# A change to a kernel

A Trainium2 kernel in Tile. Each change is traced through the code before it is run; then its result is given, and at the end why.

## The inputs

From the reference program:

~~~python
D_MODEL = 1024
BATCH = 1
SEQ = 256
DEPTH = 2
CHUNK = 64
N_MIXERS = 2
D_FF = 2816
S5_WIDTH = D_MODEL
S5_GROUP_CH = 16
S5_GROUPS = S5_WIDTH // S5_GROUP_CH
S5_STATE = 64
DT_MIN = 0.001
DT_MAX = 0.1
GMLP_BLOCK = 128
GMLP_WIDTH = D_MODEL
GMLP_HEADS = 8
GMLP_HEAD_CH = GMLP_WIDTH // GMLP_HEADS
DN_ALPHA = (2.0 * DEPTH) ** 0.25
DN_BETA = (8.0 * DEPTH) ** -0.25
LN_EPS = 1e-5
N_S5_LAYERS = (DEPTH + 1) // 2
N_GMLP_LAYERS = DEPTH // 2
kernel_name = "hybrid_s5_gmlp_macaron_deepnorm"
~~~

The reference program's inputs, by name, type and shape:

~~~text
x: float32 [1, 256, 1024]
ln_g: float32 [2, 3, 1024]
ln_b: float32 [2, 3, 1024]
ffn_w_in: float32 [2, 2, 1024, 5632]
ffn_w_out: float32 [2, 2, 2816, 1024]
s5_w_in: float32 [1, 1024, 1024]
s5_a_re: float32 [1, 64, 64]
s5_a_im: float32 [1, 64, 64]
s5_log_dt: float32 [1, 64]
s5_b_re: float32 [1, 64, 64, 16]
s5_b_im: float32 [1, 64, 64, 16]
s5_c_re: float32 [1, 64, 16, 64]
s5_c_im: float32 [1, 64, 16, 64]
s5_d: float32 [1, 1024]
s5_w_glu: float32 [1, 1024, 1024]
s5_b_glu: float32 [1, 1024]
s5_w_out: float32 [1, 1024, 1024]
g_w_in: float32 [1, 1024, 2048]
g_b_in: float32 [1, 2048]
g_ln_g: float32 [1, 1024]
g_ln_b: float32 [1, 1024]
g_w_s: float32 [1, 8, 128, 128]
g_b_s: float32 [1, 8, 128]
g_w_out: float32 [1, 1024, 1024]
~~~

## The kernel

This version passes the check below. Parts that the changes do not touch are left out, as marked.

~~~python
import math
from contextlib import ExitStack
import concourse.bass as bass
import concourse.tile as tile
from concourse import mybir
from concourse.masks import make_identity
from concourse._compat import with_exitstack
F32 = mybir.dt.float32
F32R = mybir.dt.float32r
I32 = mybir.dt.int32
AF = mybir.ActivationFunctionType
ALU = mybir.AluOpType
PSUM = bass.MemoryType.PSUM
P = 128
D = 1024
KD = D // P
SEQ = 256
DFF = 2816
FC = 256
NCH = DFF // FC
ALPHA = math.sqrt(2.0)
EPS = 1e-5
HEADS = 8
PAIRS = 32
CT = 8
T = 4
NS = SEQ // T
TWO_PI = (6.28125, 0.0019350051879882812, 3.019916050561733e-07)
LN2 = (0.693359375, -2.12194440e-4)
ROUND = 1.5 * 2.0 ** 23
SUB = 2048
SUBS = (("ffn", 0, 0), ("s5", 0, 1), ("ffn", 0, 2), ("ffn", 1, 0), ("gmlp", 1, 1), ("ffn", 1, 2))
# ... lines 33 to 39 stand in the diff
        self.specs, self.raws, self.parts = [], {}, {}
# ... lines 41 to 46 stand in the diff
    def load(self):
        i = self.n_loaded
        raw = self.raw_pool.tile([P, SUB], F32, tag="raw", name=f"raw{i}")
        for dst, src in self.specs[i]:
            self.nc.sync.dma_start(out=dst(raw), in_=src)
        self.raws[i] = raw
        self.n_loaded += 1
    def next_block(self):
        i = self.n_split
        if i == self.n_loaded:
            self.load()
        raw = self.raws.pop(i)
        hi = self.split_pool.tile([P, SUB], F32R, tag="hi", name=f"hi{i}")
        lo = self.split_pool.tile([P, SUB], F32R, tag="lo", name=f"lo{i}")
        self.parts[i] = (hi, lo)
        self.n_split += 1
        return raw, hi, lo
    def split(self, pieces=1, eng=None):
        nc = self.nc
        eng = eng or [nc.vector]
        raw, hi, lo = self.next_block()
        w = SUB // pieces
        for p in range(pieces):
            s = slice(p * w, (p + 1) * w)
            nc.scalar.copy(hi[:, s], raw[:, s])
            eng[p % len(eng)].tensor_tensor(lo[:, s], raw[:, s], hi[:, s].bitcast(F32), op=ALU.subtract)
    def split_pieces(self, n):
        nc = self.nc
        raw, hi, lo = self.next_block()
        def piece(p):
            s = slice(p * SUB // n, (p + 1) * SUB // n)
            nc.scalar.copy(hi[:, s], raw[:, s])
            nc.vector.tensor_tensor(lo[:, s], raw[:, s], hi[:, s].bitcast(F32), op=ALU.subtract)
        return piece
    def split_slowly(self):
        nc = self.nc
        raw, hi, lo = self.next_block()
        nc.scalar.copy(hi, raw)
        def rest(p):
            s = slice(p, p + SUB // 2)
# ... lines 87 to 89 left out
        return [lambda p=p: rest(p) for p in (0, SUB // 2)]
    def fill(self):
        end = len(self.specs) if self.limit is None else self.limit
        while self.n_loaded < end and self.n_loaded - self.n_split < N_RAW:
            self.load()
    def tick(self, n=1, pieces=1, eng=None):
# ... lines 96 to 99 left out
        if self.background:
            self.background.pop(0)()
# ... lines 102 to 106 left out
    def done(self, i):
        self.parts.pop(i)
        self.n_done += 1
@with_exitstack
def hybrid(ctx: ExitStack, tc: tile.TileContext, a: dict, out: bass.AP, subs=SUBS):
    nc = tc.nc
    pool = lambda name, bufs, **kw: ctx.enter_context(tc.tile_pool(name=name, bufs=bufs, **kw))
# ... lines 114 to 119 left out
    ln_p = pool("ln", 1)
# ... lines 121 to 132 left out
    ws = Stream(nc, raw_p, split_p)
    def transpose_split(src, hi, lo, n, perm=False):
        ps = mm_p.tile([P, 512], F32, tag="mm", name="tps")
        for j in range(n):
            nc.tensor.transpose(ps[:, j * P:(j + 1) * P], src[:, j * P:(j + 1) * P], ident)
        v = ps[:, :n * P].rearrange("p (n t) -> p n t", n=n)
        if perm:
            v = v.rearrange("p n (k t) -> p n t k", t=T)
            hi, lo = (x.rearrange("p n (t k) -> p n t k", t=T) for x in (hi, lo))
        nc.scalar.copy(hi, v)
# ... lines 143 to 156 left out
    def load_ln(li, si, eng):
        g = ln_p.tile([P, D], F32, tag="gam", name="gam")
        b = ln_p.tile([P, D], F32, tag="bet", name="bet")
# ... lines 160 to 162 left out
    def rstd_of(mv, eps):
        rstd = st_p.tile([P, 2], F32, tag="rstd", name="rstd")
        nc.gpsimd.tensor_scalar(rstd[:, 0:1], mv[:, 1:2], eps, 1.0, op0=ALU.add, op1=ALU.mult)
        nc.gpsimd.tensor_tensor(rstd[:, 1:2], rstd[:, 0:1], mhalf, op=ALU.pow)
        return rstd[:, 1:2]
    def normalize(dst, src, mv, rstd, g, b):
        for n in range(2):
            s = slice(512 * n, 512 * n + 512)
            nc.vector.scalar_tensor_tensor(src[:, s], in0=src[:, s], scalar=mv[:, 0:1], in1=g[:, s], op0=ALU.subtract, op1=ALU.mult)
        for n in range(2):
            s = slice(512 * n, 512 * n + 512)
            nc.vector.scalar_tensor_tensor(dst[:, s], in0=src[:, s], scalar=rstd, in1=b[:, s], op0=ALU.mult, op1=ALU.add)
    def layernorm(t, acc, gb, hscale, eps):
        r = ln_p.tile([P, D], F32, tag="r", name="r", bufs=2)
        st = st_p.tile([P, 2, 6], F32, tag="bst", name="bst")
        for n in range(2):
            s = slice(512 * n, 512 * n + 512)
            nc.vector.scalar_tensor_tensor(r[:, s], in0=h[t][:, s], scalar=hscale, in1=acc[n], op0=ALU.mult, op1=ALU.add)
# ... lines 181 to 184 left out
    def add_cols(w, col, width):
        ids = []
        for kh in range(2):
            src = w[512 * kh:512 * kh + 512, col:col + width].rearrange("(k p) n -> p k n", p=P)
            ids.append(ws.add((lambda raw: raw.rearrange("p (k n) -> p k n", k=4), src)))
        return ids
    def add_rows(w, row):
        src = w[row:row + 256, :].rearrange("(k p) n -> p k n", p=P)
        return ws.add((lambda raw: raw.rearrange("p (k n) -> p k n", k=2), src))
    def in_mm(ids, t, ps, ks):
        for k in ks:
            wh, wl = ws.get(ids[k // 4])
            s = slice(512 * (k % 4), 512 * (k % 4) + 512)
            mm3(ps, xth[t][:, k], xtl[t][:, k], wh[:, s], wl[:, s], k == 0, k == KD - 1)
    def done(ids):
        for i in ids:
            ws.done(i)
    def new_acc():
        return [acc_p.tile([P, 512], F32, tag="acc", name="acc") for _ in range(2)]
    def close(li, si, acc, blocks, mm, gb, hscale, eps, last):
        for t in range(2):
            for j, b in enumerate(blocks):
# ... lines 207 to 210 left out
                if t == 1:
                    ws.done(b)
                    if j == 0:
                        ws.tick(1, 2, [nc.gpsimd, nc.vector])
                elif j < len(blocks) - 1:
                    ws.tick()
            if t == 1 and not last:
                ws.tick(1, 2, [nc.gpsimd, nc.vector])
# ... lines 219 to 223 left out
    def plan_ffn(li, fi, fine):
        w_in, w_out = a["ffn_w_in"][li, fi], a["ffn_w_out"][li, fi]
        ids = {"in": {}, "out": {}}
        def add_in(c):
            ids["in"][c] = []
            for kh in range(2):
                parts = []
                step = 1 if fine and c == 0 else 4
                for k in range(0, 4, step):
                    row = 512 * kh + P * k
                    src = w_in[row:row + P * step, :].rearrange("(k p) (g n) -> p k g n", p=P, g=2)[:, :, :, c * FC:c * FC + FC]
                    dst = lambda raw, k=k, step=step: raw.rearrange("p (k g n) -> p k g n", k=4, g=2)[:, k:k + step]
                    if step == 1:
                        parts.append((lambda raw, dst=dst: dst(raw)[:, 0], src[:, 0]))
                    else:
                        for g in range(2):
                            parts.append((lambda raw, dst=dst, g=g: dst(raw)[:, :, g], src[:, :, g]))
                if step == 1 and kh == 0:
                    parts[2:2] = [(lambda raw: h[1], a["x"][0, P:2 * P, :])]
                ids["in"][c].append(ws.add(*parts))
        add_in(0)
        add_in(1)
        for c in range(2, NCH):
            add_in(c)
            ids["out"][c - 2] = add_rows(w_out, (c - 2) * FC)
        for c in (NCH - 2, NCH - 1):
            ids["out"][c] = add_rows(w_out, c * FC)
        return ids
    def ffn(ids, li, si, first, last):
# ... lines 253 to 259 left out
        def finish_g():
            while pend:
                c, t, g = pend.pop(0)
# ... lines 263 to 265 left out
                for m in range(2):
                    hi, lo = (new_gt(c, m)[:, j, P * t:P * t + P] for j in range(2))
                    nc.scalar.copy(hi, ps[:, m])
# ... lines 269 to 275 left out
        def step_in(c, t):
# ... lines 277 to 280 left out
            ws.tick()
# ... lines 282 to 285 left out
            ws.tick()
        def chunk_in(c):
            for m in range(2):
                ps = mm_p.tile([P, 2, SEQ], F32, tag="mm", name="ips")
                for g in range(2):
                    for k in range(KD):
                        wh, wl = ws.get(ids["in"][c][k // 4])
                        s = slice(512 * (k % 4) + FC * g + P * m, 512 * (k % 4) + FC * g + P * m + P)
                        mm3t(ps[:, g], wh[:, s], wl[:, s], k, k == 0, k == KD - 1)
                    if (m, g) == (1, 1):
                        done(ids["in"][c])
                    if g:
                        act_t(c, m, ps)
                    if (m, g) == (0, 1):
                        finish_g()
                    ws.tick()
        def act_t(c, m, ps):
            sgg = g_p.tile([P, 2, SEQ], F32, tag="sgg", name="sgg")
            sg, g = sgg[:, 0], sgg[:, 1]
            x = new_gt(c, m)
            nc.scalar.activation(sg, ps[:, 0], AF.Silu)
            nc.vector.tensor_tensor(g, ps[:, 1], sg, op=ALU.mult)
            nc.scalar.copy(x[:, 0], g)
            nc.vector.tensor_tensor(x[:, 1], g, x[:, 0].bitcast(F32), op=ALU.subtract)
        def start_in():
            ps = [mm_p.tile([P, 512], F32, tag="mm", name="ips") for _ in range(2)]
            mm = lambda t, k: in_mm(ids["in"][0], t, ps[t], [k])
            make_xt(0, parts=[0])
            split = ws.split_pieces(4)
            split(0)
            make_xt(0, parts=[1])
            mm(0, 0)
            split(1)
            make_xt(1)
            mm(0, 1)
            for k in range(2):
                mm(1, k)
            for k in range(2, 4):
# ... lines 324 to 329 stand in the diff
                for t in range(2):
                    mm(t, 4 + k)
                if k >= 2:
                    ws.tick(0)
            ws.fill()
            ws.tick(2)
            for t in range(2):
                in_act(0, t, ps[t])
            done(ids["in"][0])
        def mm_out(c, t, n, kt, ps):
            gh, gl = (gts[c, kt][:, j, P * t:P * t + P] for j in range(2))
            wh, wl = ws.get(ids["out"][c])
            s = slice(D * kt + 512 * n, D * kt + 512 * n + 512)
            mm3(ps, gh, gl, wh[:, s], wl[:, s], c == 0 and kt == 0, c == NCH - 1 and kt == 1)
        def step_out(c, t):
            if c == 0:
                acc[t] = new_acc()
            for kt in range(2):
                for n in range(2):
                    mm_out(c, t, n, kt, acc[t][n])
            if t == 1:
                ws.done(ids["out"][c])
            ws.tick()
        if first:
            start_in()
            chunk_in(1)
        else:
            step_in(0, 0)
            step_in(1, 0)
            make_xt(1)
            step_in(0, 1)
# ... lines 361 to 367 stand in the diff
                step_out(c - 2, 1)
        c0 = NCH - 3
        close(li, si, acc, [ids["out"][c] for c in range(c0, NCH)], lambda j, t, n, kt, ps: mm_out(c0 + j, t, n, kt, ps),
              gb, 2 * ALPHA, 4 * EPS, last)
    def close_mixer(ids, li, si, operand, gb, hscale, eps, last):
        def mm(j, t, n, kt, ps):
            wh, wl = ws.get(ids[j])
            k = 2 * j + kt
            s = slice(D * kt + 512 * n, D * kt + 512 * n + 512)
            mm3(ps, *operand(k, t), wh[:, s], wl[:, s], k == 0, k == KD - 1)
        acc = [new_acc(), new_acc()]
        for t in range(2):
            for n, kt in [(0, 0), (0, 1), (1, 0), (1, 1)]:
                mm(0, t, n, kt, acc[t][n])
        ws.done(ids[0])
        ws.tick()
        close(li, si, acc, ids[1:], lambda j, *args: mm(j + 1, *args), gb, hscale, eps, last)
    def plan_gmlp():
        cols = [add_cols(a["g_w_in"][0], c, 512) for c in (1024, 1536, 0, 512)]
        return cols, [add_rows(a["g_w_out"][0], 256 * b) for b in range(4)]
    def load_gmlp(pool):
        row = lambda ap: ap.broadcast_to([P, ap.shape[-1]])
        b_v = pool.tile([P, D], F32, name="b_v")
        nc.gpsimd.dma_start(out=b_v, in_=row(a["g_b_in"][0:1, D:2 * D]))
        vg = pool.tile([P, D], F32, name="vg")
        nc.gpsimd.dma_start(out=vg, in_=row(a["g_ln_g"][0:1, :]))
        vb = pool.tile([P, D], F32, name="vb")
        nc.gpsimd.dma_start(out=vb, in_=row(a["g_ln_b"][0:1, :]))
        b_u = load_column(pool, a["g_b_in"][0, 0:D], "b_u")
        b_s = pool.tile([P, HEADS, P], F32, name="b_s")
        nc.gpsimd.dma_start(out=b_s.rearrange("p h i -> p (h i)"), in_=row(a["g_b_s"].rearrange("o h i -> o (h i)")))
        w_s = pool.tile([P, HEADS, P], F32, name="w_s")
        nc.gpsimd.dma_start(out=w_s, in_=a["g_w_s"][0].rearrange("h i j -> i h j"))
        w_st = pool.tile([P, HEADS, P], F32, name="w_st")
        return b_v, vg, vb, b_u, b_s, w_s, w_st
    def prepare_gmlp(par):
        w_s, w_st = par[5:]
        for q in range(2):
# ... lines 406 to 408 left out
            nc.scalar.copy(w_st[:, 4 * q:4 * q + 4], ps.rearrange("p (h i) -> p h i", h=4))
        nc.gpsimd.memset(w_st[64:128, :, 0:64], 0.0)
    def gmlp(plan, par, pool, li, si, first, last):
        cols, rows = plan
        b_v, vg, vb, b_u, b_s, _, w_st = par
        v = [pool.tile([P, D], F32, name=f"v{t}") for t in range(2)]
        u = [pool.tile([P, SEQ], F32, name=f"u{h}") for h in range(HEADS)]
        def step_v(c, t):
            ps = mm_p.tile([P, 512], F32, tag="mm", name="zps")
            in_mm(cols[c], t, ps, range(4))
            ws.tick()
# ... lines 420 to 422 left out
            ws.tick()
            return c, t, ps
        def act_v(c, t, ps):
            z = v[t][:, 512 * c:512 * c + 512]
            nc.vector.tensor_tensor(z, ps, b_v[:, 512 * c:512 * c + 512], op=ALU.add)
            nc.scalar.activation(z, z, AF.Gelu_apprx_tanh)
        def step_u(hd):
            ids = cols[2 + hd // 4]
            ps = mm_p.tile([P, SEQ], F32, tag="mm", name="zps")
            for k in range(KD):
                wh, wl = ws.get(ids[k // 4])
# ... lines 434 to 438 left out
            ws.tick()
# ... lines 440 to 446 left out
        def spatial(hd):
# ... lines 448 to 451 left out
            for j in range(2):
                us = u[hd + j].rearrange("p (t i) -> p t i", t=2)
                x = g_p.tile([P, 2, P], F32, tag="sgg", name="x")
                nc.vector.tensor_tensor(x, ps[:, j], b_s[:, hd + j].unsqueeze(1).broadcast_to([P, 2, P]), op=ALU.add)
                nc.vector.tensor_tensor(us, us, x, op=ALU.mult)
        gated = []
        def split_g(hd):
            x = (gt_p if hd < 7 else g_p).tile([P, 2, SEQ], F32R, tag="gt" if hd < 7 else "sgg", name="gated")
            nc.scalar.copy(x[:, 0], u[hd])
# ... lines 461 to 473 left out
            if hd >= 4:
                spatial(2 * hd - 8)
                for x in range(2):
                    split_g(2 * hd - 8 + x)
        close_mixer(rows, li, si, lambda k, t: [gated[k][:, j, P * t:P * t + P] for j in range(2)], gb, ALPHA, EPS, last)
    def load_column(pool, src, name):
        t = pool.tile([P, CT], F32, name=name)
        with nc.allow_non_contiguous_dma(reason="1024 values, transposed"):
            nc.sync.dma_start(out=t, in_=src.rearrange("(j p) -> p j", p=P))
        return t
    def plan_s5():
        cols = [add_cols(a["s5_w_in"][0], c, 512) for c in (0, 512)]
        glu = [add_rows(a["s5_w_glu"][0], 256 * b) for b in range(4)]
        return cols, glu, [add_rows(a["s5_w_out"][0], 256 * b) for b in range(4)]
    def prepare_s5(sm, qp, dram):
        V, G, A = nc.vector, nc.gpsimd, nc.scalar
        MUL, ADD, SUB, MAX, MIN = ALU.mult, ALU.add, ALU.subtract, ALU.max, ALU.min
        small = lambda name: sm.tile([P, PAIRS], F32, tag="sm", name=name, bufs=8)
        both = lambda name: sm.tile([P, 2, PAIRS], F32, tag="pr", name=name, bufs=2)
        big = lambda name, shape: qp.tile(shape, F32, tag="q", name=name)
        over = lambda x, n: x.unsqueeze(len(x.shape)).broadcast_to([*x.shape, n])
        twice = lambda x: x.unsqueeze(1).broadcast_to([x.shape[0], 2, *x.shape[1:]])
        def tt(o, x, y, op, e=V):
            e.tensor_tensor(o, x, y, op=op)
            return o
        def ts(o, x, s1, op0, s2=None, op1=None, e=V):
            if op1 is None:
                s2, op1 = 1.0, MUL
            e.tensor_scalar(o, x, s1, s2, op0=op0, op1=op1)
            return o
        def stt(o, x, s, op0, y, op1):
            V.scalar_tensor_tensor(o, in0=x, scalar=s, in1=y, op0=op0, op1=op1)
            return o
# ... lines 507 to 513 stand in the diff
            tt(q, x, twice(y[:, 1]), MUL)
            tt(o[:, 0], p[:, 0], q[:, 1], SUB)
            tt(o[:, 1], p[:, 1], q[:, 0], ADD)
        def loads():
            x = val["raw"] = big("s5a", [PAIRS, 4, P])
            for j, nm in enumerate(("s5_a_re", "s5_a_im")):
                G.dma_start(out=x[:, j], in_=a[nm][0].rearrange("(q g) p -> q (g p)", g=2))
            val["dt2"] = sm.tile([PAIRS, 2], F32, name="dt2")
            G.dma_start(out=val["dt2"], in_=a["s5_log_dt"][0].rearrange("(q g) -> q g", g=2))
            for j, nm in enumerate(("s5_d", "s5_b_glu")):
                G.dma_start(out=x[CT * j:CT * j + CT, 3], in_=a[nm][0].rearrange("(j p) -> j p", p=P))
        def turn_a():
            x = val["raw"]
            A.copy(x[:, 2].rearrange("q (g p) -> q g p", g=2), over(val["dt2"], 64))
            ps = mm_p.tile([P, 512], F32, tag="mm", name="aps")
            for j in range(3):
# ... lines 530 to 535 stand in the diff
            val["ldt"] = small("ldt")
            A.copy(val["ldt"], ps[:, 2 * PAIRS:3 * PAIRS])
            dg = sm.tile([P, 2 * CT], F32, name="dg")
            res["d"], res["bg"] = dg[:, 0:CT], dg[:, CT:2 * CT]
            A.copy(res["d"], ps[:, 3 * PAIRS:3 * PAIRS + CT])
            A.mul(res["bg"], ps[:, 3 * PAIRS + CT:3 * PAIRS + 2 * CT], 0.5)
        def exp(x, name):
            v, k, r, e = small("ex"), small("ek"), small("er"), both("ee")
            o = val[name] = small(name)
            ts(v, x, -170.0, MAX, 170.0, MIN)
            ts(k, v, 1.0 / math.log(2.0), MUL, ROUND, ADD)
            ts(k, k, -ROUND, ADD)
            stt(r, k, -LN2[0], MUL, v, ADD)
            stt(r, k, -LN2[1], MUL, r, ADD)
            ts(o, r, 1.0 / 5040.0, MUL)
            for n in (720.0, 120.0, 24.0, 6.0, 2.0, 1.0):
                stt(o, o, 1.0 / n, ADD, r, MUL)
            ts(e[:, 0], k, -126.0, MAX, 127.0, MIN)
            tt(e[:, 1], k, e[:, 0], SUB)
            ts(e, e, 127.0, ADD, ROUND, ADD)
            V.tensor_scalar(e.bitcast(I32), e.bitcast(I32), 23, None, op0=ALU.logical_shift_left)
            stt(o, o, 1.0, ADD, e[:, 0], MUL)
            tt(o, o, e[:, 1], MUL)
        def angle():
            tt(val["ad"], val["aa"], twice(val["dt"]), MUL)
            th, n = val["ad"][:, 1], small("n")
            ts(n, th, 1.0 / (2.0 * math.pi), MUL, ROUND, ADD)
            ts(n, n, -ROUND, ADD)
            for part in TWO_PI:
                stt(th, n, -part, MUL, th, ADD)
            ts(th, th, 3.1415925, MIN, -3.1415925, MAX)
            z = val["zs"][0]
            A.activation(z[:, 0], th, AF.Sin, scale=0.5)
            A.activation(z[:, 1], th, AF.Sin)
        def lambdas():
            aa, z, mag, lam, l1 = val["aa"], val["zs"][0], val["mag"], val["lam"][1], val["l1"]
            tt(z[:, 0], z[:, 0], z[:, 0], MUL)
            ts(z[:, 0], z[:, 0], -2.0, MUL, 1.0, ADD)
            tt(lam, z, twice(mag), MUL)
            tt(m4, mag, mag, MUL)
            tt(m4, m4, m4, MUL)
            sq = both("sq")
            den = val["den"] = small("den")
            tt(sq, aa, aa, MUL)
            tt(den, sq[:, 0], sq[:, 1], ADD)
            V.reciprocal(den, den)
            ts(l1[:, 0], lam[:, 0], -1.0, ADD)
            V.tensor_copy(l1[:, 1], lam[:, 1])
        def coefs():
# ... lines 585 to 591 stand in the diff
            c = cf[T - 1]
            tt(c[:, 0], p[:, 0], q[:, 1], ADD)
            tt(c[:, 1], p[:, 1], q[:, 0], SUB)
            tt(c, c, twice(val["den"]), MUL)
            for t in reversed(range(T - 1)):
# ... lines 597 to 605 stand in the diff
            tt(sq, z, z, MUL, G)
            tt(o[:, 0], sq[:, 0], sq[:, 1], SUB, G)
            tt(o[:, 1], z[:, 0], z[:, 1], MUL, G)
            ts(o[:, 1], o[:, 1], 2.0, MUL, e=G)
            tt(sq, o, o, MUL, G)
            tt(s, sq[:, 0], sq[:, 1], ADD, G)
            ts(s, s, -0.5, MUL, 1.5, ADD, e=G)
            tt(o, o, twice(s), MUL, G)
        def base_table(level):
            if level == 0:
                val["base"] = ln_p.tile([P, 2, PAIRS, 16], F32, tag="gam", name="base")
                G.memset(val["base"][:, 0, :, 0:1], 1.0)
                G.memset(val["base"][:, 1, :, 0:1], 0.0)
            L, z = 1 << level, val["zs"][level + 2]
            zc, zn = (over(z[:, j], L) for j in range(2))
            c, s = (val["base"][:, j, :, 0:L] for j in range(2))
            oc, os = (val["base"][:, j, :, L:2 * L] for j in range(2))
            t = sm.tile([P, 256], F32, tag="fm", name="bt", bufs=2)[:, 0:PAIRS * L].rearrange("p (q k) -> p q k", k=L)
            tt(oc, c, zc, MUL, G)
            tt(t, s, zn, MUL, G)
            tt(oc, oc, t, SUB, G)
            tt(os, c, zn, MUL, G)
            tt(t, s, zc, MUL, G)
            tt(os, os, t, ADD, G)
        def table(r, level):
            q = slice(8 * r, 8 * r + 8)
            if level == 4:
                val["tb"] = big("tb", [P, 2, 8, NS])
                A.copy(val["tb"][:, :, :, 0:16], val["base"][:, :, q])
            L, z, tb = 1 << level, val["zs"][level + 2], val["tb"]
            x = ln_p.tile([P, 2, 2, 8, 32], F32, tag="r", name="tx", bufs=2)[:, :, :, :, 0:L]
            for j in range(2):
                tt(x[:, j], tb[:, :, :, 0:L], twice(over(z[:, j, q], L)), MUL)
            tt(tb[:, 0, :, L:2 * L], x[:, 0, 0], x[:, 1, 1], SUB)
            tt(tb[:, 1, :, L:2 * L], x[:, 0, 1], x[:, 1, 0], ADD)
            if level == 5:
# ... lines 642 to 655 stand in the diff
            G.memset(val["s"], 0.0)
        def b_rows(j, part):
# ... lines 658 to 665 stand in the diff
        def b_turn(j, part):
            w = big("w", [P, 8, P])
            V.transpose(w.rearrange("p j s -> p (j s)"), val["s"].rearrange("p j s g c -> p (j s g c)"))
            G.dma_start(out=res["rows"][2 * part:2 * part + 2, :, j].rearrange("t p q s -> p t q s"),
                        in_=w.rearrange("p (t q) s -> p t q s", t=2))
        def b_load():
# ... lines 672 to 697 stand in the diff
            src = a[("s5_c_re", "s5_c_im")[j]][0].rearrange("(r e g) c (b p) -> g b e c r p", e=2, g=2, b=2)
            for sq in range(4):
                for e in range(2):
                    r = 32 * sq + 16 * e
                    G.dma_start(out=val["cz"][r:r + 16, j], in_=src[sq // 2, sq % 2, e])
        def c_turn():
            cc = val["cc"] = big("cc", [P, 2, PAIRS, 16])
            V.transpose(cc.rearrange("p j q c -> p (j q c)"), val["cz"].rearrange("p j r c -> p (j r c)"))
            A.mul(cc[:, 1], cc[:, 1], -1.0)
# ... lines 707 to 718 stand in the diff
                G.dma_start(out=res["tc"][:, :, s:s + 128].rearrange("t p x -> p t x"),
                            in_=val["c", d, j].rearrange("p (t q) g c -> p t (q g c)", t=CT))
        def k_products(d):
            if d == 0:
                val["k"] = ln_p.tile([P, CT, 3, 32], F32, tag="bet", name="k")
            n = 2 if d == 0 else 1
            ps = mm_p.tile([P, CT, n, 32], F32, tag="mm", name="kps")
            for ct in range(CT):
                for j in range(2):
                    for q in range(4):
                        c = res["c", j] if d == 0 else val["c", d, j].rearrange("p q g c -> p q (g c)").unsqueeze(1)
# ... lines 730 to 782 stand in the diff
            while work and work[0][0] <= ticks[0] and (credit[0] > 0.0 or work[0][1] == 0):
                _, cost, f = work.pop(0)
                credit[0] -= cost
                f()
            ticks[0] += 1
            if work:
                ws.background.insert(0, tick)
        ws.background.append(tick)
        return res
    def s5(plan, res, qp, li, si, first, last):
        cols, glu, rows = plan
        V, G = nc.vector, nc.gpsimd
        MUL, ADD, SUB = ALU.mult, ALU.add, ALU.subtract
        y = [ln_p.tile([P, 4, SEQ], F32, tag="r", name="y", bufs=2) for _ in range(2)]
        uu = [qp.tile([P, 16, 2, NS // 2], F32, tag="q", name="uu") for _ in range(2)]
        w = [qp.tile([P, 2, 4, P], F32, tag="q", name="w") for _ in range(2)]
        tcs = [qp.tile([P, D], F32, tag="q", name="tc") for _ in range(2)] + [ln_p.tile([P, D], F32, tag="gam", name="tc")]
        fm = [res["sm"].tile([P, 4, NS], F32, tag="fm", name="fm", bufs=2) for _ in range(2)]
        for x in fm:
            G.memset(x[:, :, 0:1], 0.0)
        buf, pend = {}, []
        def buffers():
            buf["yps"] = [mm_p.tile([P, 512], F32, tag="mm", name="yps")[:, 0:SEQ] for _ in range(2)]
        def early_buffers():
            t = [gt_p.tile([P, 2, 4, NS], F32, tag="gt", name="rot") for _ in range(7)]
            buf.update(p=t[0:2], v=t[2], s=t[3], o=t[4:6], h=t[6],
                       pps=[mm_p.tile([P, 2, 4, NS], F32, tag="mm", name="pps") for _ in range(2)])
        def step(c, t, mid=lambda: None):
            ps = acc_p.tile([P, 512], F32, tag="acc", name="ups")
            in_mm(cols[c], t, ps, range(4))
            mid()
            in_mm(cols[c], t, ps, range(4, KD))
            ut = g_p.tile([P, 512], F32, tag="sgg", name="ut")
            nc.scalar.copy(ut, ps)
# ... lines 817 to 820 left out
        def turn_u():
            c, t, ut = pend.pop(0)
# ... lines 823 to 825 left out
            dst = y[c].rearrange("p j (t h k) -> p j t h k", t=T, h=2)[:, :, :, t]
            nc.scalar.copy(dst, ps.rearrange("p j (t k) -> p j t k", t=T))
        def load_w(ct):
            nc.sync.dma_start(out=w[ct % 2], in_=res["rows"][ct])
        def load_tc(ct):
            nc.sync.dma_start(out=tcs[ct % 3], in_=res["tc"][ct])
        def factors(ct):
            m = res["m4"][:, 4 * ct:4 * ct + 4].unsqueeze(2).broadcast_to([P, 4, NS - 1])
            nc.scalar.copy(fm[ct % 2][:, :, 1:NS], m)
# ... lines 835 to 841 left out
        def turned(dst, src, ct):
            tab = tcs[ct % 3][:, 0:512].rearrange("p (j q k) -> p j q k", j=2, q=4)
            for j in range(2):
                V.tensor_tensor(dst[j], src, tab[:, j].unsqueeze(1).broadcast_to([P, 2, 4, NS]), op=MUL)
        def sums(dst, src, ops):
            c, s = src
            for j in range(2):
                x, z = (c[:, 0], s[:, 1]) if j == 0 else (c[:, 1], s[:, 0])
                G.tensor_tensor(dst[:, j], x, z, op=ops[j])
        def scan(ct):
            f = fm[ct % 2].rearrange("p q k -> p (q k)")
            for j in range(2):
                x, z = (buf[n][:, j].rearrange("p q k -> p (q k)") for n in "sv")
                V.tensor_tensor_scan(x, f, z, 0.0, op0=MUL, op1=ADD)
        def read_out(ct):
            x = buf["h"]
            ps = buf["yps"][ct % 2].rearrange("p (t k) -> p t k", t=T)
            u = y[ct // 4][:, ct % 4].rearrange("p (t k) -> p t k", t=T)
            c2 = tcs[ct % 3][:, 512:D].rearrange("p (d j q c) -> p d j q c", d=2, j=2, q=4)
            qs = [slice(32 * q, 32 * q + 32) for q in range(4)]
            for j in range(2):
                for q in range(4):
                    nc.tensor.matmul(ps[qs[q], T - 1], res["c", j][:, 0, 4 * ct + q], x[:, j, q], start=j == 0, stop=j == 1,
                                     tile_position=(0, 32 * q))
            for d in range(T - 1):
                for q in range(4):
                    nc.tensor.matmul(ps[qs[q], d:T - 1], kd[qs[q], ct, d], u[qs[q], 0:T - 1 - d], start=d == 0, stop=False,
                                     tile_position=(32 * q, 32 * q))
            for t in range(T - 1):
                for j in range(2):
                    for q in range(4):
                        c = res["c", j][:, 1, 4 * ct + q] if t == 0 else c2[:, t - 1, j, q]
                        nc.tensor.matmul(ps[qs[q], t, 1:NS], c, x[:, j, q, 0:NS - 1], start=False, stop=t == T - 2 and j == 1,
                                         tile_position=(0, 32 * q))
        def activate(ct):
            yc = y[ct // 4][:, ct % 4]
            V.scalar_tensor_tensor(yc, in0=yc, scalar=res["d"][:, ct:ct + 1], in1=buf["yps"][ct % 2], op0=MUL, op1=ADD)
            nc.scalar.activation(yc, yc, AF.Gelu_apprx_tanh)
            nc.scalar.copy(yx(ct, 0), yc.rearrange("p (t k) -> p t k", t=2))
        def yx(ct, j):
            return xt[:, :, j, ct]
        def split_y(ct):
            yc = y[ct // 4][:, ct % 4]
            G.tensor_tensor(yx(ct, 1), yc.rearrange("p (t k) -> p t k", t=2), yx(ct, 0).bitcast(F32), op=SUB)
        acc = []
        def open_gate():
            for _ in range(4):
# ... lines 889 to 891 left out
        def gate(ct, heads=range(CT)):
            wh, wl = ws.get(glu[ct // 2])
            yh, yl = (yx(ct, j) for j in range(2))
            for n in heads:
# ... lines 896 to 899 left out
                nc.tensor.matmul(o, wl[:, s], yh, start=False, stop=ct == CT - 1 and n % 2 == 1)
            if ct % 2 and n == CT - 1:
                ws.done(glu[ct // 2])
        def half(n):
            return (buf["p"][0], buf["p"][1], buf["v"], buf["s"])[n // 2][:, n % 2].rearrange("p q k -> p (q k)")
        def tanh(n):
            nc.scalar.activation(half(n), acc[n // 2][:, n % 2], AF.Tanh, bias=res["bg"][:, n:n + 1], scale=0.5)
        def finish(n):
            x = half(n)
            z = buf["o"][n % 2][:, 0].rearrange("p q k -> p (q k)")
            V.scalar_tensor_tensor(z.rearrange("p (k t) -> p t k", t=T), in0=x.rearrange("p (t k) -> p t k", t=T), scalar=1.0,
                                   in1=y[n // 4][:, n % 4].rearrange("p (t k) -> p t k", t=T), op0=ADD, op1=MUL)
# ... lines 912 to 914 left out
            else:
                nc.scalar.copy(yx(n, 0), z)
            V.tensor_tensor(yx(n, 1), z, yx(n, 0).bitcast(F32), op=SUB)
        ws.limit = glu[-1] + 1
# ... lines 919 to 928 left out
        def start():
# ... lines 930 to 933 left out
            sums(buf["v"], buf["p"], (ADD, SUB))
# ... lines 935 to 937 left out
            sums(buf["h"], buf["o"], (SUB, ADD))
        step(1, 1, start)
        kd = ln_p.tile([P, CT, 3, 32], F32, tag="bet", name="kd")
        nc.sync.dma_start(out=kd.rearrange("p t d c -> p (t d c)"), in_=res["k"])
        load_tc(2)
        later = []
        slow = lambda: later.extend(ws.split_slowly())
        rest = lambda i: later.pop(0)() if later and i else None
        slow()
        buffers()
        for i in range(CT + 2):
            if i + 1 < CT:
                inject(i + 1)
            if i + 3 < CT:
# ... lines 952 to 955 left out
            if 0 < i < CT:
                turned(buf["p"], buf["pps"][i % 2], i)
            rest(i)
            if i == CT:
                gate(i - 2, range(CT // 2))
            if 0 <= i - 1 < CT:
                read_out(i - 1)
                if i + 2 < CT:
                    load_tc(i + 2)
            if 0 <= i - 2 < CT:
                gate(i - 2, range(CT // 2 if i == CT else 0, CT))
            if 0 < i < CT:
                sums(buf["v"], buf["p"], (ADD, SUB))
            if 0 < i < CT:
                scan(i)
            if i == CT - 1:
                activate(i - 1)
                split_y(i - 1)
            if 0 < i < CT:
                turned(buf["o"], buf["s"], i)
                sums(buf["h"], buf["o"], (SUB, ADD))
            if 0 <= i - 1 < CT and i != CT - 1:
# ... lines 978 to 984 left out
        ws.limit = None
        for n in range(CT):
            tanh(n)
        for n in range(CT):
# ... lines 989 to 992 left out
    with tc.manual_schedule():
        plans = []
        for n, (kind, li, si) in enumerate(subs):
# ... lines 996 to 1001 left out
        kinds = [k for k, _, _ in subs]
# ... lines 1003 to 1007 left out
        ws.fill()
# ... lines 1009 to 1011 left out
        for n, (kind, li, si) in enumerate(subs):
            first, last = n == 0, n == len(subs) - 1
            nxt = kinds[n + 1] if kind == "ffn" and not last else kind
            if nxt != "ffn":
                if stack is None:
                    stack = ExitStack()
                    if nxt == "gmlp":
                        gm = stack.enter_context(tc.tile_pool(name="gm", bufs=1))
                        par = load_gmlp(gm)
                        ws.background += [lambda: None] * 12 + [lambda: prepare_gmlp(par)]
                    else:
                        sm = stack.enter_context(tc.tile_pool(name="sm", bufs=1))
                        qp = stack.enter_context(tc.tile_pool(name="qp", bufs=N_Q))
                        dr = stack.enter_context(tc.tile_pool(name="dr", bufs=1, space=bass.MemoryType.DRAM))
                        res = prepare_s5(sm, qp, dr)
            if kind == "s5" or kind == "gmlp":
                while ws.background:
                    ws.background.pop(0)()
# ... lines 1030 to 1033 left out
            else:
                s5(plans[n], res, qp, li, si, first, last)
# ... lines 1036 to 1038 left out
_INS = ["x", "ln_g", "ln_b", "ffn_w_in", "ffn_w_out", "s5_w_in", "s5_a_re", "s5_a_im", "s5_log_dt", "s5_b_re", "s5_b_im",
# ... lines 1040 to 1056 left out
~~~

## The check

Each version is built for the chip and then run in the instruction-level simulator with its race detector on. The run must end, and the outputs must be finite and agree with the reference within bounds. A version can fail by a data race, a semaphore race, a deadlock, NaN or inf, wrong values, a read of memory that it has not written, or a refusal by the build. The simulator fills memory that was never written with NaN and refuses most reads of bytes that still belong to an earlier tile. Tile gives a tile its slot at its first write; tiles of one tag take their slots in the order in which the code first writes them, while other ready work may be reordered; a deadlock over slots is found when the kernel is built. The race detector takes semaphore waits and drains, with what follows from them, as order. Queue order serves between TensorE's matmuls and transposes, except in the row-tile case below; on another engine it does not order a compute instruction's write after an earlier compute instruction's read, whatever the distance. It also counts as data races, when nothing orders them, two engines on one PSUM bank and 32-partition quadrant, reads included; two matmuls from different row tiles of one tiling mode into one bank and quadrant; and two Pool instructions in which different Q7 cores both read or both write the same 16 partitions, the cores being counted from each operand's start partition. A wait on an engine's compute instruction covers its earlier compute instructions. Most reads of SBUF or PSUM bytes last written under another tensor's name are refused, padding included.

## Change 1, to the kernel above

~~~diff
--- before.py
+++ after.py
@@ -33,7 +33,7 @@
 N_SPLIT = 5
 N_RAW = 3
 N_Q = 6
-PREP_US = 1.3
+PREP_US = 1.4
 class Stream:
     def __init__(self, nc, raw_pool, split_pool):
         self.nc, self.raw_pool, self.split_pool = nc, raw_pool, split_pool
@@ -41,6 +41,7 @@
         self.n_loaded = self.n_split = self.n_done = 0
         self.background = []
         self.limit = None
+        self.early = lambda: None
     def add(self, *parts):
         self.specs.append(parts)
         return len(self.specs) - 1
@@ -324,6 +325,7 @@
                 split(k)
                 for t in range(2):
                     mm(t, k)
+            ws.early()
             split = ws.split_pieces(4)
             for k in range(4):
                 split(k)
@@ -361,7 +363,7 @@
             step_in(1, 1)
         for c in range(2, NCH):
             chunk_in(c)
-            if c == NCH - 2:
+            if c == NCH - 1:
                 gb = load_ln(li, si, nc.gpsimd)
             if c < NCH - 1:
                 step_out(c - 2, 0)
@@ -507,7 +509,7 @@
         m4 = sm.tile([P, PAIRS], F32, name="m4")
         val = {}
         res = {"m4": m4, "sm": sm, "rows": dram.tile([CT, P, 2, 4, P], F32, name="rows"), "tc": dram.tile([CT, P, D], F32, name="tc"),
-               "k": dram.tile([P, CT * 3 * 32], F32, name="kd")}
+               "k": dram.tile([P, CT * 3 * 32], F32, name="kd"), "cf": dram.tile([P, T, 2 * PAIRS], F32, name="cf")}
         def cmul(o, x, y):
             p, q = both("p"), both("q")
             tt(p, x, twice(y[:, 0]), MUL)
@@ -530,6 +532,7 @@
                 nc.tensor.transpose(ps[:, PAIRS * j:PAIRS * j + PAIRS], x[:, j], ident[:PAIRS, :PAIRS])
             nc.tensor.transpose(ps[:, 3 * PAIRS:3 * PAIRS + 2 * CT], x[:2 * CT, 3], ident[:2 * CT, :2 * CT])
             ch = big("ch", [P, 16, 2, PAIRS])
+            val["bf"] = ch[:, 7]
             val.update(aa=ch[:, 0], ad=ch[:, 1], lam=[None, ch[:, 3], ch[:, 4], ch[:, 5]], l1=ch[:, 6],
                        zs=[ch[:, 2]] + [ch[:, 9 + i] for i in range(7)])
             A.copy(val["aa"], ps[:, 0:2 * PAIRS].rearrange("p (j q) -> p j q", j=2))
@@ -585,7 +588,8 @@
             aa, lam, l1 = val["aa"], val["lam"], val["l1"]
             fac = big("fac", [P, 2 * T, 2, PAIRS])
             cf = val["cf"] = [fac[:, t] for t in range(T)]
-            val["cq"] = fac[:, T:2 * T].rearrange("p a b c -> p (a b c)").rearrange("p (r j s) -> p r j s", r=2, s=4)
+            val["cq"] = fac[:, T:2 * T].rearrange("p s r j -> p r j s")
+            val["cqs"], val["cfs"] = fac[:, T:2 * T], fac[:, 0:T]
             p, q = both("p"), both("q")
             tt(p, l1, twice(aa[:, 0]), MUL)
             tt(q, l1, twice(aa[:, 1]), MUL)
@@ -597,9 +601,12 @@
                 cmul(cf[t], cf[t + 1], lam[1])
             for d in (2, 3):
                 cmul(lam[d], lam[d - 1], lam[1])
-        def spread(t):
-            for sq in range(4):
-                A.copy(val["cq"][32 * t:32 * t + 32, :, :, sq], val["cf"][t][32 * sq:32 * sq + 32])
+        def spread():
+            G.dma_start(out=res["cf"], in_=val["cfs"].rearrange("p t r j -> p t (r j)"))
+            for t in range(T):
+                G.dma_start(out=val["cqs"][32 * t:32 * t + 32].rearrange("p s r j -> p s (r j)"),
+                            in_=res["cf"][:, t].rearrange("(s p) x -> p s x", p=32))
+            A.copy(val["bf"], val["cf"][T - 1])
         def seed(i):
             z, o = val["zs"][i], val["zs"][i + 1]
             sq, s = (sm.tile([P, *n, PAIRS], F32, tag=f"z{len(n)}", name="zq", bufs=1) for n in ((2,), ()))
@@ -642,14 +649,14 @@
                 for i in range(2):
                     G.dma_start(out=res["tc"][2 * r + i, :, 0:512].rearrange("p (j x) -> p j x", j=2),
                                 in_=tb[:, :, 4 * i:4 * i + 4].rearrange("p j q k -> p j (q k)"))
-        def load_b(j, half):
-            nm = ("s5_b_re", "s5_b_im")[j]
-            bq = val["bq", j, half] = big(f"bq{j}", [P, 16, 4, 16])
-            src = a[nm][0].rearrange("(q g) (b p) c -> g b p q c", g=2, b=2)
-            for sq in range(4):
-                G.dma_start(out=bq[0:32, :, sq], in_=src[sq // 2, sq % 2][:, 16 * half:16 * half + 16])
-        def copy_b(j, half, n):
-            bq = val["bq", j, half]
+        def load_b(part):
+            bq = val["bq", part] = big("bq", [P, 2, 8, 4, 16])
+            for j, nm in enumerate(("s5_b_re", "s5_b_im")):
+                src = a[nm][0].rearrange("(q g) (b p) c -> g b p q c", g=2, b=2)
+                for sq in range(4):
+                    G.dma_start(out=bq[0:32, j, :, sq], in_=src[sq // 2, sq % 2][:, 8 * part:8 * part + 8])
+        def copy_b(part, n):
+            bq = val["bq", part]
             A.copy(bq[n:2 * n], bq[0:n])
         def clear_rows():
             val["s"] = ln_p.tile([P, 8, 4, 2, 16], F32, tag="bet", name="s")
@@ -658,8 +665,7 @@
             h = slice(8 * part, 8 * part + 8)
             prod = ln_p.tile([P, 2, 8, 4, 16], F32, tag="r", name="prod", bufs=2)
             for i in range(2):
-                bq = val["bq", i, part // 2][:, 8 * (part % 2):8 * (part % 2) + 8]
-                tt(prod[:, i], bq, over(val["cq"][:, i ^ j, h], 16), MUL)
+                tt(prod[:, i], val["bq", part][:, i], over(val["cq"][:, i ^ j, h], 16), MUL)
             for g in range(2):
                 x = slice(2 * g, 2 * g + 2)
                 tt(val["s"][:, :, x, g], prod[:, 0, :, x], prod[:, 1, :, x], (SUB, ADD)[j])
@@ -672,26 +678,30 @@
             b = val["b"] = big("b", [P, 2, PAIRS, 16])
             for j, nm in enumerate(("s5_b_re", "s5_b_im")):
                 G.dma_start(out=b[:, j], in_=a[nm][0].rearrange("(q g) p c -> (g p) q c", g=2))
-        def pads():
-            val["bar"] = [ln_p.tile([P, PAIRS, 2, 16], F32, tag="r", name=f"bar{j}", bufs=2) for j in range(2)]
-            for j in range(2):
+        def pads(j):
+            if j < 2:
                 x = qp.tile([P, 2, PAIRS, 2, 16], F32, tag="c", name=f"cm{j}", bufs=2)
                 val["c", 0, j], val["c", 1, j] = x[:, 0], x[:, 1]
                 res["c", j] = x.rearrange("p d q g c -> p d q (g c)")
                 G.memset(x, 0.0)
-                G.memset(val["bar"][j], 0.0)
+            else:
+                val["bar"] = [ln_p.tile([P, PAIRS, 2, 16], F32, tag="r", name=f"bar{j}", bufs=2) for j in range(2)]
+                for x in val["bar"]:
+                    G.memset(x, 0.0)
         def pad(dst, src):
             for g in range(2):
                 s = slice(64 * g, 64 * g + 64)
                 A.copy(dst[s, :, g], src[s])
         def product(j, x, y, dst, signs):
-            pq = big("pq", [P, 2, PAIRS, 16])
+            if "pq" not in val:
+                val["pq"] = ln_p.tile([P, 2, PAIRS, 16], F32, tag="gam", name="pq")
+            pq = val["pq"]
             tt(pq[:, 0], x[:, j], over(y[:, 0], 16), MUL)
             tt(pq[:, 1], x[:, 1 - j], over(y[:, 1], 16), MUL)
             tt(pq[:, 0], pq[:, 0], pq[:, 1], signs[j])
             pad(dst, pq[:, 0])
         def b_bar(j):
-            product(j, val["b"], val["cf"][T - 1], val["bar"][j], (SUB, ADD))
+            product(j, val["b"], val["bf"], val["bar"][j], (SUB, ADD))
         def c_load(j):
             if j == 0:
                 val["cz"] = big("cz", [P, 2, 16, 32])
@@ -707,12 +717,9 @@
             for j in range(2):
                 pad(val["c", 0, j], cc[:, j])
         def c_lam(d, j):
-            if d > 1 and j == 0:
-                if d == 2:
-                    val["cl"] = [big("cl", [P, PAIRS, 2, 16]) for _ in range(2)]
-                    for x in val["cl"]:
-                        G.memset(x, 0.0)
-                val["c", d, 0], val["c", d, 1] = val["cl"]
+            if d > 1:
+                val["c", d, j] = big("cl", [P, PAIRS, 2, 16])
+                G.memset(val["c", d, j], 0.0)
             product(j, val["cc"], val["lam"][d], val["c", d, j], (ADD, SUB))
             if d > 1:
                 s = 512 + 256 * (d - 2) + 128 * j
@@ -730,53 +737,54 @@
                         nc.tensor.matmul(ps[32 * q:32 * q + 32, ct], val["bar"][j][:, 4 * ct + q].rearrange("p g c -> p (g c)"),
                                          c[:, :, 4 * ct + q], start=j == 0, stop=j == 1, tile_position=(0, 32 * q))
             A.copy(val["k"][:, :, d:d + n], ps)
-            if d:
+            if d == 2:
                 G.dma_start(out=res["k"], in_=val["k"].rearrange("p t d c -> p (t d c)"))
         work = []
         def add(first, cost, f, *args):
             work.append((first, cost, lambda: f(*args)))
-        add(0, 0, loads)
-        add(1, 0, c_load, 0)
-        add(2, 0, c_load, 1)
-        add(2, 0, pads)
-        add(3, 0, b_load)
-        add(4, 0.1, turn_a)
-        add(5, 2.4, lambda: exp(val["ldt"], "dt"))
-        add(6, 1.0, angle)
-        add(7, 2.4, lambda: exp(val["ad"][:, 0], "mag"))
-        add(8, 1.3, c_turn)
-        add(9, 1.3, lambdas)
-        add(10, 0, seed, 0)
-        add(10, 3.0, coefs)
-        for t in range(T):
-            add(11, 0, spread, t)
-        for i, (f, *args) in enumerate([(b_bar, 0), (b_bar, 1), (c_lam, 1, 0), (c_lam, 1, 1), (k_products, 0), (c_lam, 2, 0),
-                                        (c_lam, 2, 1), (k_products, 2), (c_lam, 3, 0), (c_lam, 3, 1)]):
-            add(12, 0 if f is k_products else 1.8, f, *args)
-            if i < 6:
-                add(12, 0, seed, i + 1)
-        for level in range(4):
-            add(20 + level, 0, base_table, level)
-        add(24, 0, clear_rows)
-        for j in range(2):
-            add(24, 0, load_b, j, 0)
+        loads()
+        ws.early = turn_a
+        add(1, 2.4, lambda: exp(val["ldt"], "dt"))
+        add(2, 1.0, angle)
+        add(3, 2.4, lambda: exp(val["ad"][:, 0], "mag"))
+        add(2, 0, load_b, 0)
+        add(4, 1.3, lambdas)
+        add(4, 0, seed, 0)
+        add(5, 3.0, coefs)
+        add(5, 0, spread)
+        add(6, 0, clear_rows)
+        for i in range(1, 4):
+            add(6, 0, seed, i)
+        for n in (32, 64):
+            add(6, 0, copy_b, 0, n)
+        add(7, 0, load_b, 1)
+        late = [(seed, 4), (base_table, 0), (seed, 5), (base_table, 1), (seed, 6), (base_table, 2), (base_table, 3), (pads, 0), (pads, 1)]
+        for part in range(4):
+            if part:
+                for n in (32, 64):
+                    add(10, 0, copy_b, part, n)
+            for j in range(2):
+                add(10, 1.9, b_rows, j, part)
+                add(10, 1.3, b_turn, j, part)
+                if late:
+                    add(10, 0, *late.pop(0))
+            if part < 2:
+                add(10, 0, load_b, part + 2)
+        for x in late:
+            add(10, 0, *x)
         for r in range(4):
             for level in (4, 5):
-                add(25, (1.1, 1.9)[level - 4], table, r, level)
-            if r < 2:
-                for n in (32, 64):
-                    add(28, 0, copy_b, r, 0, n)
-        for part in range(4):
-            for j in range(2):
-                add(30, 1.9, b_rows, j, part)
-                add(30, 1.3, b_turn, j, part)
-            if part == 0:
-                for j in range(2):
-                    add(30, 0, load_b, j, 1)
-            if part == 1:
-                for j in range(2):
-                    for n in (32, 64):
-                        add(30, 0, copy_b, j, 1, n)
+                add(20, (1.1, 1.9)[level - 4], table, r, level)
+            if r == 1:
+                add(20, 0, c_load, 0)
+                add(20, 0, c_load, 1)
+        add(20, 0, pads, 2)
+        add(20, 0, b_load)
+        add(30, 1.3, c_turn)
+        for f, *args in [(c_lam, 1, 0), (b_bar, 0), (b_bar, 1), (c_lam, 1, 1)] + [(c_lam, d, j) for d in (2, 3) for j in range(2)]:
+            add(30, 2.1, f, *args)
+        add(50, 0, k_products, 0)
+        add(51, 0, k_products, 2)
         credit, ticks = [0.0], [0]
         def tick():
             credit[0] = min(credit[0] + PREP_US, 1.5 * PREP_US)
~~~

### Trace

1. The hunks in order.
- `PREP_US` goes from 1.3 to 1.4.
- `Stream` gains `early`, called in `start_in` between the two split loops.
- `load_ln` moves from c == 9 to c == 10 (NCH = 11); it fills tags gam and bet.
- A DRAM tile `cf` [128, 4, 64] is added.
- `val["bf"] = ch[:, 7]`.
- `cq` becomes a permuted view of `fac[:, 4:8]`, and `spread` goes through DRAM.
- `load_b` and `copy_b` work per part, on [P, 2, 8, 4, 16] in tag q.
- `pads` is split three ways.
- `pq` moves from tag q to tag gam.
- `cl` becomes one tile per (d, j).
- The work list is reordered.

2. `early`. `prepare_s5` runs in the sub loop before the ffn is emitted, so `ws.early = turn_a` is set before `start_in`. `loads()` has already issued its DMAs into `s5a` and `dt2`. `turn_a` needs one "mm" PSUM slot while `ps[0]` and `ps[1]` are open. Are there more than two slots? `s5` holds two `yps` and two `pps` of that tag together, so there are at least four. The transposes go to a different bank from the open accumulations. `ident` has already served the transposes of `make_xt`. Closed.

3. Is `val["ldt"]` there at the first `exp`? The first printed ticks of `start_in` come after `ws.early()`: `ws.tick(0)` for k = 2 and 3, which are indices 0 and 1. `exp` has first = 1. `turn_a` is emitted before both.

4. `spread`. The old code set cq[32t+p, r, j, s] = cf[t][32s+p, r, j]. The new store writes DRAM cf[P, t, (r j)]. The load takes `res["cf"][:, t]` as "(s p) x -> p s x" with p = 32, giving [32, 4, 64], into `cqs[32t:32t+32]`, also [32, 4, 64]. The view "p s r j -> p r j s" then yields the same element. The four loads cover all 128 partitions before `b_rows`. Tile tracks the DRAM tile, as a store followed by a dependent load requires, because queue order alone does not order a DMA that reads what an earlier DMA writes; the Trainium skill's DMA page demands the completion wait.

5. Is the permuted operand legal? `over(val["cq"][:, i ^ j, h], 16)` has free steps 1, 64, 0 with counts 8, 4, 16: three free dims, all inside one partition row. `table` already uses `twice(over(z[:, j, q], L))` on VectorE with steps 0, 1, 0, also three unmergeable dims. The other operands are contiguous and all start at partition 0.

6. `bf`. `ch` has 16 rows; rows 0–6 and 9–15 are in use, so row 7 is free. `A.copy(val["bf"], val["cf"][T - 1])` writes [P, 2, 32] in `spread`, well before `b_bar`. This lets `fac` be released after the last `b_rows`.

7. `load_b` for part 1: destination `bq[0:32, j, :, sq]` is [32, 8, 16] and the source slice 8:16 is [32, 8, 16]. `copy_b` fills 32:64, then 64:128. `b_rows` reads `val["bq", part][:, i]`, [P, 8, 4, 16], the same eight pairs as `h`. Parts 0 to 3 each have both copies before their rows.

8. Tag q, six slots.
- s5a, then ch, then bq0 (tick 3), fac (tick 5) and bq1 (tick 7). s5a dies in `turn_a`.
- During the rows ch, fac and two bq are live, leaving two slots for `w`. `load_b(part + 2)` follows the last reader of bq[part].
- During the tables: ch, tb, cz and rotating tb, with b only after them.
- At the end b dies after `b_bar(1)` and cz after `c_turn`. The live set is ch, cc and four cl, exactly six, with nothing else requested before `k_products(2)`.

Could four `cl` tiles deadlock? Each one's slot depends only on earlier instructions, so no cycle arises. Each tile is 1024 floats or fewer, as `ch` already is.

9. Ticks, by hand. Credit is 2.1 at tick 1. `exp` leaves −0.3; tick 2 runs `angle` (0.1); tick 3 runs `exp` (−0.9) and `load_b(0)`; tick 4 runs `lambdas` (−0.8); tick 5 runs `coefs` (−2.4) and `spread`; tick 6 the clear and seeds; tick 7 `load_b(1)`. Credit is back at 2.1 by tick 10. Rows cost 8 × 3.2 = 25.6 and tables 12, so `c_turn` starts when 2.1 + 1.4m > 37.6, m = 26, tick 36. The last `c_lam` needs 2.1 + 1.4m > 53.6, m = 37, tick 47. `k_products` come at 50 and 51.

10. Does `load_ln` then split the life of `base`, `pq` or `k` in the single gam and bet slots? Printed calls before it: 3 in `start_in`, 4 in `chunk_in(1)`, 8 × 6 for c = 2..9, and 4 for c = 10, making 59. Indices 0–58 precede it, beyond 51. The inside of `tick` is partly left out, but the background pop is unconditional in the printed lines. So gam runs base, pq, LayerNorm; bet runs s, k, LayerNorm, with no interleaving. `close`, which uses `gb`, still comes after c == 10.

11. Tag r, two slots: `prod` and `tx` all precede `pads(2)`, which takes both as `bar`. They end at tick 51, before `layernorm` wants `r`. Good.

12. Order of producers. `late` gives seed 4, base 0, seed 5, base 1, seed 6, base 2, base 3, pads 0, then pads 1 after the loop. Base levels 0..3 read zs 2..5, from seeds 1..4. Table levels 4 and 5 read zs 6 and 7, from seeds 5 and 6. Seeds 1–3 ran at tick 6. `c_turn` pads into `val["c", 0, j]` after both memsets, and `b_bar` follows `pads(2)`.

13. `c_lam` and `k_products`. `val["c", 1, j]` still aliases `cm{j}`, cleared by `pads`. For d = 2 both `cl` tiles stay until `k_products(2)`, which fills column 2 after `k_products(0)` filled 0 and 1; the store on `d == 2` matches the only nonzero call. `pq` is reused serially; its next VectorE write must wait for the ScalarE pads, a dependency that Tile emits.

14. Weighing. No certain or likely fault turned up. The riskiest new accesses are the DRAM bounce in `spread`, closed by the tracked tile `res["cf"]` and the matching index maps, and the gam slot shared by `base`, `pq` and LayerNorm, closed by `if c == NCH - 1` against tick 51. The remaining risk is in left-out tick lines. The forecast is a pass.

Verdict before the run: it passes the check (chance of passing: 85 in 100).

### Result

The version passed the check.

## Why change 1 passed

A near version deadlocked:

~~~text
DeadlockException: Deadlock detected!
Tile raw15_935 (needed by I-936, InstDMACopy from kernel.py::52) is waiting for a slot of tag 'raw' of pool 'raw' (bufs=3); all of that tag's slots are held by raw12_713, raw13_751, raw14_777.
Tile w_888 (needed by I-889, InstStreamTranspose from kernel.py::675) is waiting for a slot of tag 'q' of pool 'qp' (bufs=6); all of that tag's slots are held by bq0_359, bq0_818, bq1_364, bq1_823, ch_205, fac_475.
If the tiles on a line above must be live at the same time, raise bufs= for their tag or give some of them another tag.
  line 1065, in kernel: with tile.TileContext(nc) as tc:
~~~

From that version to this one (the hunks that bear on the fault; 2 others are left out):

~~~diff
--- before.py
+++ after.py
@@ -650,12 +650,12 @@
                     G.dma_start(out=res["tc"][2 * r + i, :, 0:512].rearrange("p (j x) -> p j x", j=2),
                                 in_=tb[:, :, 4 * i:4 * i + 4].rearrange("p j q k -> p j (q k)"))
-        def load_b(j, half):
-            nm = ("s5_b_re", "s5_b_im")[j]
-            bq = val["bq", j, half] = big(f"bq{j}", [P, 16, 4, 16])
-            src = a[nm][0].rearrange("(q g) (b p) c -> g b p q c", g=2, b=2)
-            for sq in range(4):
-                G.dma_start(out=bq[0:32, :, sq], in_=src[sq // 2, sq % 2][:, 16 * half:16 * half + 16])
-        def copy_b(j, half, n):
-            bq = val["bq", j, half]
+        def load_b(part):
+            bq = val["bq", part] = big("bq", [P, 2, 8, 4, 16])
+            for j, nm in enumerate(("s5_b_re", "s5_b_im")):
+                src = a[nm][0].rearrange("(q g) (b p) c -> g b p q c", g=2, b=2)
+                for sq in range(4):
+                    G.dma_start(out=bq[0:32, j, :, sq], in_=src[sq // 2, sq % 2][:, 8 * part:8 * part + 8])
+        def copy_b(part, n):
+            bq = val["bq", part]
             A.copy(bq[n:2 * n], bq[0:n])
         def clear_rows():
@@ -666,6 +666,5 @@
             prod = ln_p.tile([P, 2, 8, 4, 16], F32, tag="r", name="prod", bufs=2)
             for i in range(2):
-                bq = val["bq", i, part // 2][:, 8 * (part % 2):8 * (part % 2) + 8]
-                tt(prod[:, i], bq, over(val["cq"][:, i ^ j, h], 16), MUL)
+                tt(prod[:, i], val["bq", part][:, i], over(val["cq"][:, i ^ j, h], 16), MUL)
             for g in range(2):
                 x = slice(2 * g, 2 * g + 2)
@@ -768,11 +769,6 @@
                 if late:
                     add(10, 0, *late.pop(0))
-            if part == 0:
-                for j in range(2):
-                    add(10, 0, load_b, j, 1)
-            if part == 1:
-                for j in range(2):
-                    for n in (32, 64):
-                        add(10, 0, copy_b, j, 1, n)
+            if part < 2:
+                add(10, 0, load_b, part + 2)
         for x in late:
             add(10, 0, *x)
~~~

The tightest place is tag `q` of `qp`, six slots, while the `b_rows` run. The change moves the tables after the rows, so `ch` (it holds the `zs` and `lam` views that `table` and `c_lam` still read) stays live beside `fac`.

In the near version each `bq` tile held 16 pairs of one component, so parts 0 and 1 shared two tiles. `add(10, 0, load_b, j, 1)` after part 0 brought in two more while part 1 still had to read the first two. The message lists exactly these: two `bq0`, two `bq1`, `ch_205`, `fac_475`. `w_888`, by the order of the work list the first `w` of part 1, waited for a slot, while the half-0 tiles wait for the `b_rows` emitted after it. The `raw15` line is likely the same blockage reaching the weight stream.

Now `load_b(part)` makes one tile for both components, and `add(10, 0, load_b, part + 2)` follows the last reader of `bq[part]`: two `bq`, `ch`, `fac`, and two slots for `w`.

The earlier kernel had the four half tiles too, but its rows came after the tables, when `ch` was dead: five tiles and a slot for `w`. The deciding rule, slots of a tag being held until the last reader, comes from the message and the code.

On a chip. No chip run of this version is shown, and a pass in the simulator leaves that open.

The trace in hindsight. The forecast was right. Step 8 decided it: ch, fac and two bq leave two slots for `w`, with `load_b(part + 2)` after the last reader. Recounted: credits −0.3, 0.1, −0.9, −0.8, −2.4; 25.6 + 12; ticks 36 and 47; 3 + 4 + 48 + 4 = 59 calls; three free dims in step 5.

Step 2's claim that `ident` had already served `make_xt`, and step 10's count of ticks, lean on left-out lines. The pass settles in the simulator the doubts over the DRAM bounce in `spread`, and at the build those over the gam and bet slots and the four `cl` tiles. Step 14 ranked `spread` and gam as riskiest; the near run shows the q slots were tighter.

To carry over. When work is reordered over a pool tag, list every tile of that tag still to be read at each new request, including ones whose last reader has moved later: here the moved tables kept `ch` alive and took the slot that `w` had used.
